# A change to a kernel

A Trainium2 kernel in Tile. Each change is traced through the code before it is run; then its result is given, and at the end why.

## The inputs

From the reference program:

~~~python
D_MODEL = 1024
BATCH = 1
SEQ = 256
DEPTH = 1
DEC_BATCH = 1
DEC_SEQ = 256
PAST_LEN = 128
N_META = 16
GRID_W = 64
CONV_WIDTH = 512
CONV_GROUPS = 8
CONV_KERNEL = 3
N_HEADS = 8
N_KV_HEADS = 2
Q_PER_KV = N_HEADS // N_KV_HEADS
HEAD_DIM = 64
AXIS_DIM = HEAD_DIM // 2
ROPE_THETA = 10000.0
Q_BLOCK = 128
ATTN_WIDTH = N_HEADS * HEAD_DIM
KV_WIDTH = N_KV_HEADS * HEAD_DIM
MIX_WIDTH = CONV_WIDTH + ATTN_WIDTH
IN_WIDTH = 3 * CONV_WIDTH + ATTN_WIDTH + 2 * KV_WIDTH
IN_SPLITS = [CONV_WIDTH, 2 * CONV_WIDTH, 3 * CONV_WIDTH,
             3 * CONV_WIDTH + ATTN_WIDTH, 3 * CONV_WIDTH + ATTN_WIDTH + KV_WIDTH]
PEER_HEADS = 8
PEER_NKEYS = 128
PEER_EXPERTS = PEER_NKEYS * PEER_NKEYS
PEER_QDIM = 256
PEER_HALF = PEER_QDIM // 2
PEER_TOPK = 16
PEER_CHUNK = 256
EPS = 1e-6
kernel_name = 'hymba_conv_gqa_peer_encoder'
_drawn_inputs = setup_inputs
def setup_inputs(seed: int = 0) -> dict:
    key = jax.random.key(seed)
    ks = jax.random.split(key, 16)
    nrm = jax.random.normal
    f32 = jnp.float32
    return {
        'x_prompt': nrm(ks[0], (BATCH, SEQ, D_MODEL), f32),
        'x_sample': nrm(ks[1], (DEC_BATCH, DEC_SEQ, D_MODEL), f32),
        'meta_tokens': nrm(ks[2], (N_META, D_MODEL), f32),
        'norm_mix_g': 1.0 + 0.05 * nrm(ks[3], (DEPTH, D_MODEL), f32),
        'w_in': nrm(ks[4], (DEPTH, D_MODEL, IN_WIDTH), f32) * D_MODEL ** -0.5,
        'conv_w': nrm(ks[5], (DEPTH, CONV_KERNEL, CONV_WIDTH), f32) * CONV_KERNEL ** -0.5,
        'q_norm_g': 1.0 + 0.05 * nrm(ks[6], (DEPTH, HEAD_DIM), f32),
        'k_norm_g': 1.0 + 0.05 * nrm(ks[7], (DEPTH, HEAD_DIM), f32),
        'conv_out_g': 1.0 + 0.05 * nrm(ks[8], (DEPTH, CONV_WIDTH), f32),
        'attn_out_g': 1.0 + 0.05 * nrm(ks[9], (DEPTH, ATTN_WIDTH), f32),
        'w_out': nrm(ks[10], (DEPTH, MIX_WIDTH, D_MODEL), f32) * MIX_WIDTH ** -0.5,
        'norm_ffn_g': 1.0 + 0.05 * nrm(ks[11], (DEPTH, D_MODEL), f32),
        'peer_wq': nrm(ks[12], (DEPTH, D_MODEL, PEER_HEADS * PEER_QDIM), f32) * D_MODEL ** -0.5,
        'peer_subkeys': nrm(ks[13], (DEPTH, PEER_HEADS, 2, PEER_NKEYS, PEER_HALF), f32) * PEER_HALF ** -0.5,
        'peer_u': nrm(ks[14], (DEPTH, PEER_EXPERTS, D_MODEL), f32) * D_MODEL ** -0.5,
        'peer_v': nrm(ks[15], (DEPTH, PEER_EXPERTS, D_MODEL), f32) * 0.25,
    }
def setup_inputs(seed=0):
    import zlib
    import numpy as np
    out = dict(_drawn_inputs(seed))
    spreads = {}
    factors = {}
    for name, (base, spread) in spreads.items():
        noise = np.random.default_rng([zlib.crc32(name.encode()), seed]).standard_normal(out[name].shape)
        drawn = base * np.exp(spread * noise) if base else spread * noise
        out[name] = __import__('jax').numpy.asarray(drawn.astype(out[name].dtype))
    for name, factor in factors.items():
        out[name] = (out[name] * factor).astype(out[name].dtype)
    return out
~~~

## The kernel

This version passes the check below. Parts that the changes do not touch are left out, as marked.

~~~python
from contextlib import ExitStack
import concourse.bass as bass
import concourse.tile as tile
from concourse import mybir
from concourse.masks import make_identity
from concourse._compat import with_exitstack
F32 = mybir.dt.float32
F32R = mybir.dt.float32r
F16 = mybir.dt.float16
U32 = mybir.dt.uint32
AF = mybir.ActivationFunctionType
ALU = mybir.AluOpType
AX = mybir.AxisListType
PSUM = bass.MemoryType.PSUM
DRAM = bass.MemoryType.DRAM
P = 128
D = 1024
NC = 8
NT = 4
SEQ = 256
NM = 16
LK = NM + SEQ
EPS = 1e-6
NEG = -3.0e38
KTOP = 16
PH = 8
STARTS = [0, 16, 24, 29, 33, 36, 38, 40, 42, 43, 44, 45, 46, 47, 48, 49]
NCAND = 50
TD = 384
GSH = float(2 ** 14)
ST = 64
NST = TD // ST
JG = 8
OC = 8
RA = 56
RPH = 3
RPD = 3
HB = {"u": 2, "v": 3}
RB = {"u": 2, "v": 3}
GP2 = 0
GBUF = 5
GEND = 2
GLA = 2
WF = 3.0
@with_exitstack
def encoder_layer(ctx: ExitStack, tc: tile.TileContext, xp, xs_, meta, vec, w_in, w_out, wq,
                  skT, qkg, gffn, rope, iota16, dec, u_t, u_n, v_n, yp, ys, tap=None):
    nc = tc.nc
    act = nc.scalar
    dve = nc.vector
    pool = nc.gpsimd
    pe = nc.tensor
    if tap is None:
        tap = lambda *a: None
    def sb(name, bufs, side="left"):
        return tc.tile_pool(name=name, bufs=bufs, side=side, reuse_waits="tile")
    def ps(name, bufs):
        return tc.tile_pool(name=name, bufs=bufs, space=PSUM, reuse_waits="tile")
    cst = ctx.enter_context(sb("cst", 1))
    drm = ctx.enter_context(tc.tile_pool(name="drm", bufs=1, space=DRAM))
    h = cst.tile([P, NT, D], F32, name="h")
    def load_x(t):
        nc.sync.dma_start(h[:, t, :], (xp, xs_)[t // 2][(t % 2) * P:(t % 2 + 1) * P, :])
    load_x(0)
    ident = cst.tile([P, P], F32, name="ident")
    make_identity(nc, ident)
    ident16 = cst.tile([P, P], F16, name="ident16")
    dve.tensor_copy(ident16, ident)
    vecs = cst.tile([P, 36], F32, name="vecs")
    gmix = vecs[:, 0:8]
# ... lines 71 to 74 left out
    xg = cst.tile([P, D], F32, name="xg")
    mhalf = cst.tile([P, 16], F32, name="mhalf")
    pool.memset(mhalf, -0.5)
    NTD = TD // P
    T0 = NT - NTD
    def rms_scale(stats, src, col, tmp):
        act.activation(tmp, src, AF.Square, accum_out=stats[:, col:col + 1])
    def rsqrt(out, stats, n, scale):
        dve.tensor_scalar(stats, stats, scale, EPS, op0=ALU.mult, op1=ALU.add)
        pool.tensor_tensor(out, stats, mhalf[:stats.shape[0], :n], op=ALU.pow)
    def split_ps(hi, lo, psrc, g):
        act.activation(hi, psrc, AF.Copy, scale=g)
        dve.scalar_tensor_tensor(lo, psrc, g, hi.bitcast(F32), op0=ALU.mult, op1=ALU.subtract)
    with ExitStack() as p1:
        wp = p1.enter_context(sb("wp", 2))
        cat = p1.enter_context(sb("cat", 1))
        catT = [cat.tile([P, NC, 512], F32R, name=f"catT{i}") for i in range(2)]
# ... lines 92 to 97 left out
        def weights(src, s, eng, pool_=None):
            raw = wp.tile([P, NC, 256], F32, tag="wraw", name="wraw")
            eng.dma_start(raw, src[:, s])
            hi = wp.tile([P, NC, 256], F32R, tag="whi", name="whi")
            lo = wp.tile([P, NC, 256], F32R, tag="wlo", name="wlo")
            act.activation(hi, raw, AF.Copy)
            dve.tensor_tensor(lo, raw, hi.bitcast(F32), op=ALU.subtract)
            return hi, lo
        p1x = ExitStack()
        xtp = p1x.enter_context(sb("xtp", 1))
        xT = [xtp.tile([P, NC, 2, LK], F32R, name=f"xT{i}") for i in range(2)]
# ... lines 109 to 111 left out
        mt = tmp.tile([P, D], F32, tag="pr", name="mt", bufs=1)[:NM]
# ... lines 113 to 115 left out
        qg = one.tile([P, 4, 64], F32, name="qg")
        nc.sync.dma_start(qg, bass.AP(tensor=qkg.tensor, offset=qkg.offset, ap=[[0, P], [64, 4], [1, 64]]))
        rp = tmp.tile([P, 2, 2, 64], F32, tag="yn", name="rp")
        nc.sync.dma_start(rp, rope)
        def norm_x(t, ss):
            stat = tmp.tile([P, 1], F32, tag="stat", name="stat")
            rsqrt(stat, ss, 1, 1.0 / D)
            x = tmp.tile([P, D], F32, tag="xs", name="xs")
            dve.tensor_scalar(x, h[:, t, :], stat, None, op0=ALU.mult)
            return x
        def norm_T(dst, x, g):
            for c4 in range(2):
                pt = pst.tile([P, 4, P], F32, tag="tr", name="pt")
                for cc in range(4):
                    c = 4 * c4 + cc
                    pe.transpose(pt[:, cc, :], x[:, c * P:(c + 1) * P], ident)
                for cc in range(4):
                    c = 4 * c4 + cc
                    split_ps(dst(0, c), dst(1, c), pt[:, cc], g[:, c:c + 1])
        ss1 = tmp.tile([P, NT], F32, tag="ss1", name="ss1")
        for t in range(NT):
            sq = tmp.tile([P, D], F32, tag="sq", name="sq", bufs=1)
            rms_scale(ss1, h[:, t, :], t, sq)
            norm_T(lambda i, c: xT[i][:, c, t // 2, NM + (t % 2) * P:NM + (t % 2 + 1) * P], norm_x(t, ss1[:, t:t + 1]), gmix)
            if t == 1:
                mstat = one.tile([NM, 2], F32, name="mstat")
                sq = tmp.tile([P, D], F32, tag="sq", name="sq", bufs=1)
# ... lines 143 to 145 left out
                pm = pst.tile([P, NC, NM], F32, tag="tr", name="pm")
                for c in range(NC):
                    pe.transpose(pm[:, c, :], mt[:, c * P:(c + 1) * P], ident[:NM, :NM])
                mg = tmp.tile([P, NC, NM], F32, tag="kd", name="mg")
                dve.tensor_tensor(mg, pm, gmix[:, :, None].to_broadcast([P, NC, NM]), op=ALU.mult)
                for s in range(2):
                    act.activation(xT[0][:, :, s, 0:NM], mg, AF.Copy)
                    dve.tensor_tensor(xT[1][:, :, s, 0:NM], mg, xT[0][:, :, s, 0:NM].bitcast(F32), op=ALU.subtract)
        tap("xT0", xT[0].bitcast(F32))
        tap("xT1", xT[1].bitcast(F32))
        rt = one.tile([P, 2, 4, 64], F32, name="rt")
# ... lines 157 to 159 left out
        qT = one.tile([P, 4, 512], F32, tag="qT", name="qT")
        kT = one.tile([P, 2, 2, LK], F32, name="kT")
        v_sb = one.tile([P, NT, P], F32, name="v_sb")
        vm = one.tile([NM, P], F32, name="vm")
        vblk = one.tile([P, 8, 64], F32, name="vblk")
        pool.memset(vblk, 0.0)
        def mm3(out, st_, mv, lo_first=False):
            n = 0
            for c in range(NC):
                for a, b in ((0, 0), (0, 1), (1, 0)):
                    pe.matmul(out, st_(a, c), mv(b, c), start=(n == 0), stop=(n == 3 * NC - 1))
                    n += 1
        def normrope(pq, nh, qt, kind, name):
            n = nh * 64
            view = pq.rearrange("p (h d) -> p h d", d=64)
            sq = tmp.tile([P, D], F32, tag="sq", name="sq", bufs=1)
            act.activation(sq[:, :n], pq, AF.Square)
            stat = tmp.tile([P, 8], F32, tag="qst", name="qst")
            dve.tensor_reduce(stat[:, :nh], sq[:, :n].rearrange("p (h d) -> p h d", d=64), axis=AX.X, op=ALU.add)
            rsqrt(stat[:, 4:4 + nh], stat[:, :nh], nh, 1.0 / 64)
            a = tmp.tile([P, nh, 64], F32, tag="ra", name="ra")
            b = tmp.tile([P, nh, 64], F32, tag="rb", name="rb")
            dve.tensor_tensor(a, view, rt[:, qt:qt + 1, kind, :].to_broadcast([P, nh, 64]), op=ALU.mult)
            v5 = pq.rearrange("p (h a f d) -> p h a f d", a=2, f=2, d=16)
            b5 = b.rearrange("p h (a f d) -> p h a f d", a=2, f=2)
            s5 = rt[:, qt:qt + 1, kind + 1, :].rearrange("p o (a f d) -> p o a f d", a=2, f=2)
# ... lines 186 to 189 left out
            dve.tensor_tensor(a, a, stat[:, 4:4 + nh, None].to_broadcast([P, nh, 64]), op=ALU.mult)
            return a
        def k_T(a, rows, dst):
            pk = pst.tile([P, 2, P], F32, tag="tr", name="pk")
            for kv in range(2):
                kd = tmp.tile([P, 2, 64], F32, tag="kd", name="kd")
                dve.tensor_copy(kd[:rows], a[:rows, kv:kv + 1, :].to_broadcast([rows, 2, 64]))
                pe.transpose(pk[:, kv, :rows], kd[:rows].rearrange("p a d -> p (a d)"), ident[:rows, :rows])
            for d_ in dst:
                act.activation(d_, pk[:, :, :rows], AF.Copy)
        w2 = w_kv
        for t in (0, 1, -1, 2, 3):
            pk = psm.tile([P, 256], F32, tag="mm", name="pkv")
            if t < 0:
                mm3(pk, lambda a, c: xT[a][:, c, 0, 0:P], lambda b, c: w2[b][:, c, :])
                sq = tmp.tile([P, D], F32, tag="sq", name="sq", bufs=1)
                act.activation(sq[:NM, :P], pk[:NM, :P], AF.Square)
                stat = tmp.tile([P, 8], F32, tag="qst", name="qst")
                dve.tensor_reduce(stat[:NM, :2], sq[:NM, :P].rearrange("p (h d) -> p h d", d=64), axis=AX.X, op=ALU.add)
                rsqrt(stat[:NM, 4:6], stat[:NM, :2], 2, 1.0 / 64)
                a = tmp.tile([P, 4, 64], F32, tag="ra", name="ra")
# ... lines 211 to 213 left out
                k_T(a, NM, [kT[:, :, 0, 0:NM], kT[:, :, 1, 0:NM]])
                act.activation(vm, pk[:NM, P:256], AF.Copy)
                for hd in range(8):
                    nc.sync.dma_start(vblk[hd * NM:(hd + 1) * NM, hd, :], vm[:, (hd // 4) * 64:(hd // 4) * 64 + 64])
            else:
                s, qt = t // 2, t % 2
                mm3(pk, lambda a, c: xT[a][:, c, s, NM + qt * P:NM + (qt + 1) * P], lambda b, c: w2[b][:, c, :])
                a = normrope(pk[:, :P], 2, qt, 2, "k")
                k_T(a, P, [kT[:, :, s, NM + qt * P:NM + (qt + 1) * P]])
                act.activation(v_sb[:, t, :], pk[:, P:256], AF.Copy)
        for sl in range(2):
            hi, lo = weights(w_in, 1 + sl, nc.sync)
            w2 = (hi, lo)
            for t in range(NT):
                s, qt = t // 2, t % 2
                pq = psm.tile([P, 256], F32, tag="mm", name="pq")
                mm3(pq, lambda a, c: xT[a][:, c, s, NM + qt * P:NM + (qt + 1) * P], lambda b, c: w2[b][:, c, :])
                a = normrope(pq, 4, qt, 0, "q")
                pt = pst.tile([P, 2, P], F32, tag="tr", name="ptq")
                av = a.rearrange("p h d -> p (h d)")
                for i in range(2):
                    pe.transpose(pt[:, i, :], av[:, i * P:(i + 1) * P], ident)
                act.activation(qT[:, 2 * sl:2 * sl + 2, t * P:(t + 1) * P], pt, AF.Copy, scale=0.125)
        tap("qT", qT)
        tap("kT", kT)
        tap("vblk", vblk)
        def attention(t):
            s = t // 2
            pr = tmp.tile([P, 8, LK], F32, tag="pr", name="pr", bufs=1)
            sm = tmp.tile([P, 4, 8], F32, tag="sm", name="sm")
            pv = psv.tile([P, 8, 64], F32, tag="pv", name="pv")
            for hd in range(8):
                o = (hd % 2) * 64
                psc = pss.tile([P, LK], F32, tag="sc", name="psc")
                pe.matmul(psc, qT[o:o + 64, hd // 2, t * P:(t + 1) * P], kT[o:o + 64, hd // 4, s, :], start=True, stop=True)
                dve.tensor_reduce(sm[:, 1, hd:hd + 1], psc, axis=AX.X, op=ALU.max, negate=True)
                act.activation(pr[:, hd, :], psc, AF.Exp, bias=sm[:, 1, hd:hd + 1],
                               accum_out=sm[:, 2, hd:hd + 1])
            pmt = pst.tile([P, P], F32, tag="tr", name="pmt")
            prm = tmp.tile([P, 8, NM], F32, tag="prm", name="prm")
            dve.tensor_copy(prm, pr[:, :, 0:NM])
            pe.transpose(pmt, prm.rearrange("p h m -> p (h m)"), ident)
            pms = tmp.tile([P, P], F32, tag="pms", name="pms")
            act.activation(pms, pmt, AF.Copy)
            pe.matmul(pv.rearrange("p h d -> p (h d)"), pms, vblk.rearrange("p h d -> p (h d)"),
                      start=True, stop=False, skip_group_check=True)
            for h2 in range(4):
                pt = pst.tile([P, 2, 2, P], F32, tag="tr", name="ptp")
                for a in range(2):
                    for b in range(2):
                        pe.transpose(pt[:, a, b, :], pr[:, 2 * h2 + a, NM + b * P:NM + (b + 1) * P], ident)
                pT = tmp.tile([P, 2, 2, P], F32, tag="pT", name="pT")
                act.activation(pT, pt, AF.Copy)
                for b in range(2):
                    for a in range(2):
                        hd = 2 * h2 + a
                        kv = hd // 4
                        pe.matmul(pv[:, hd, :], pT[:, a, b, :], v_sb[:, 2 * s + b, kv * 64:(kv + 1) * 64],
                                  start=False, stop=(b == 1), skip_group_check=True)
            return pv, sm
        def attention_out(t, pv, sm):
            sq = tmp.tile([P, D], F32, tag="sq", name="sq", bufs=1)
            act.activation(sq[:, :512], pv, AF.Square)
            st2 = tmp.tile([P, 4, 8], F32, tag="st2", name="st2")
            dve.tensor_reduce(st2[:, 0], sq[:, :512].rearrange("p (h d) -> p h d", d=64), axis=AX.X, op=ALU.add)
            dve.reciprocal(st2[:, 1], sm[:, 2])
            dve.tensor_tensor(st2[:, 0], st2[:, 0], st2[:, 1], op=ALU.mult)
            dve.tensor_tensor(st2[:, 0], st2[:, 0], st2[:, 1], op=ALU.mult)
            rsqrt(st2[:, 2], st2[:, 0], 8, 1.0 / 64)
            dve.tensor_tensor(st2[:, 3], st2[:, 2], st2[:, 1], op=ALU.mult)
            yn = tmp.tile([P, 8, 64], F32, tag="yn", name="yn")
            dve.tensor_tensor(yn, pv, st2[:, 3, :, None].to_broadcast([P, 8, 64]), op=ALU.mult)
            pt = pst.tile([P, 4, P], F32, tag="tr", name="pty")
            ynf = yn.rearrange("p h d -> p (h d)")
            for i in range(4):
                pe.transpose(pt[:, i, :], ynf[:, i * P:(i + 1) * P], ident)
            for i in range(4):
                split_ps(catT[0][:, 4 + i, t * P:(t + 1) * P], catT[1][:, 4 + i, t * P:(t + 1) * P], pt[:, i, :], ag[:, i:i + 1])
        ones_b = one.tile([P, 2], F32, name="ones_b")
# ... lines 293 to 295 left out
        ycv = one.tile([P, 4, 512], F32, name="ycv")
        cst_ps = []
        wsl = {}
        def conv_w(n):
            sl = n // 2
            if sl not in wsl:
                wsl[sl] = weights(w_in, 3 + sl, nc.sync)
            return wsl[sl], (n % 2) * P
        def conv_chunk(i):
            cb = []
            for which in range(3):
                w2, o = conv_w(3 * i + which)
                for s in range(2):
                    n = 258 if which < 2 else 256
                    pc = psm.tile([P, 258], F32, tag="mm", name="pc")
                    mm3(pc[:, :n], lambda a, c: w2[a][:, c, o:o + P], lambda b, c: xT[b][:, c, s, LK - n:LK])
                    if which == 0:
                        cs = tmp.tile([P, 258], F32, tag="cs", name="cs")
                        act.activation(cs, pc, AF.Copy)
                        cb.append(cs)
                    elif which == 1:
                        u = tmp.tile([P, 258], F32, tag="u", name="u")
                        dve.tensor_tensor(u[:, 0:257], pc[:, 1:258], cb[s][:, 1:258], op=ALU.mult)
                        pool.memset(u[:, 257:258], 0.0)
                        y = tmp.tile([P, 256], F32, tag="cy", name="cy")
                        act.activation(y, u[:, 1:257], AF.Copy, scale=cw[:, i, 1:2])
                        dve.scalar_tensor_tensor(y, u[:, 0:256], cw[:, i, 0:1], y, op0=ALU.mult, op1=ALU.add)
                        dve.scalar_tensor_tensor(y, u[:, 2:258], cw[:, i, 2:3], y, op0=ALU.mult, op1=ALU.add)
                        cb[s] = y
                    else:
                        dve.tensor_tensor(ycv[:, i, s * SEQ:(s + 1) * SEQ], pc[:, :256], cb[s], op=ALU.mult)
        sel = one.tile([2, 2, 64], F32, name="sel")
        dve.tensor_copy(sel, ident[0:2, 0:2, None].to_broadcast([2, 2, 64]))
        def conv_norm(i):
            sq = tmp.tile([P, D], F32, tag="sq", name="sq", bufs=1)
            act.activation(sq[:, :512], ycv[:, i, :], AF.Square)
            pc = pst.tile([P, NT, 2], F32, tag="tr", name="pcs")
            for t in range(NT):
                pe.matmul(pc[:, t, :], sq[:, t * P:(t + 1) * P], ones_b, start=True, stop=True)
            cstat = tmp.tile([P, 2, NT, 2], F32, tag="cstat", name="cstat")
            dve.tensor_scalar(cstat[:, 0], pc, 1.0 / 64, EPS, op0=ALU.mult, op1=ALU.add)
            pool.tensor_tensor(cstat[:, 1], cstat[:, 0], mhalf[:, 0:8].rearrange("p (t a) -> p t a", a=2), op=ALU.pow)
            pcr = pst.tile([2, NT, P], F32, tag="tr", name="pcr")
            for t in range(NT):
                pe.transpose(pcr[:, t, :], cstat[:, 1, t, :], ident)
            crT = tmp.tile([2, 512], F32, tag="crT", name="crT", bufs=1)
            act.activation(crT, pcr.rearrange("p t q -> p (t q)"), AF.Copy)
            pb = pst.tile([P, 512], F32, tag="tr", name="pb")
            pe.matmul(pb, sel.rearrange("p a d -> p (a d)"), crT, start=True, stop=True)
            yn = tmp.tile([P, 512], F32, tag="yn", name="cyn")
            dve.scalar_tensor_tensor(yn, pb, cg[:, i:i + 1], ycv[:, i, :], op0=ALU.mult, op1=ALU.mult)
            act.activation(catT[0][:, i, :], yn, AF.Copy)
            dve.tensor_tensor(catT[1][:, i, :], yn, catT[0][:, i, :].bitcast(F32), op=ALU.subtract)
        for i in range(4):
            o = attention(i)
            if i:
                conv_norm(i - 1)
            conv_chunk(i)
            attention_out(i, *o)
        conv_norm(3)
        tap("catT0", catT[0].bitcast(F32))
        tap("catT1", catT[1].bitcast(F32))
        p1x.close()
        ss2 = one.tile([P, NT, 4], F32, name="ss2")
        for sl in range(4):
            w2 = weights(w_out, sl, nc.sync)
            for t in range(NT):
                po = psm.tile([P, 256], F32, tag="mm", name="po")
                mm3(po, lambda a, c: catT[a][:, c, t * P:(t + 1) * P], lambda b, c: w2[b][:, c, :])
                hs = h[:, t, sl * 256:(sl + 1) * 256]
                dve.tensor_tensor(hs, po, hs, op=ALU.add)
                sq = tmp.tile([P, D], F32, tag="sq", name="sq", bufs=1)
                act.activation(sq[:, :256], hs, AF.Square, accum_out=ss2[:, t, sl:sl + 1])
        tap("h", h)
        gf = one.tile([P, D], F32, tag="qT", name="gf")
# ... lines 371 to 374 left out
        xn0 = [xz.tile([P, NC, P], F32R, name=f"xz{i}") for i in range(2)]
        xf = [xnp.tile([P, NC, TD], F32R, name=f"xn{i}") for i in range(2)]
        for t in range(NT):
            sst = tmp.tile([P, 2], F32, tag="sst", name="sst")
            dve.tensor_reduce(sst[:, 0:1], ss2[:, t], axis=AX.X, op=ALU.add)
            rsqrt(sst[:, 1:2], sst[:, 0:1], 1, 1.0 / D)
            x = xg if t < T0 else tmp.tile([P, D], F32, tag="xs", name="xs")
            dve.scalar_tensor_tensor(x, h[:, t, :], sst[:, 1:2], gf, op0=ALU.mult, op1=ALU.mult)
            for c4 in range(2):
                pt = pst.tile([P, 4, P], F32, tag="tr", name="pt")
                for cc in range(4):
                    c = 4 * c4 + cc
                    pe.transpose(pt[:, cc, :], x[:, c * P:(c + 1) * P], ident)
                sl = slice(4 * c4, 4 * c4 + 4)
                o = (t - T0) * P
                hi, lo = (xn0[i][:, sl, :] if t < T0 else xf[i][:, sl, o:o + P] for i in range(2))
                act.activation(hi, pt, AF.Copy)
                dve.tensor_tensor(lo, pt, hi.bitcast(F32), op=ALU.subtract)
    selp = ctx.enter_context(sb("sel", 1))
    gate_all = selp.tile([P, NT, P], F32, name="gate_all")
    idx_i = selp.tile([P, NT, P], F16, name="idx_i")
    idx_j = selp.tile([P, NT, P], F16, name="idx_j")
    eidx = selp.tile([P, P], U32, name="eidx")
# ... lines 398 to 400 left out
    gdram = drm.tile([NST, P, P, ST], F32, name="gdram")
    rdram = drm.tile([P, RA, TD], F32, name="rdram")
    pe_mark = [None]
    def table(pool_, raw, j, kind, src):
        if j // 2 not in raw:
            r = pool_.tile([P, 2, D], F32, tag=kind + "raw", name=kind + "raw", bufs=RB[kind])
            nc.sync.dma_start(r, src[:, (j // 2) * 2:(j // 2) * 2 + 2])
            raw[j // 2] = r
        r = raw[j // 2][:, j % 2, :]
        hi = pool_.tile([P, D], F32R, tag=kind + "hi", name=kind + "hi", bufs=HB[kind])
        lo = pool_.tile([P, D], F32R, tag=kind + "lo", name=kind + "lo", bufs=HB[kind])
        act.activation(hi, r, AF.Copy)
        dve.tensor_tensor(lo, r, hi.bitcast(F32), op=ALU.subtract)
        return hi, lo
    uraw = {}
    def s_block(j):
        w2 = table(upool, uraw, j, "u", u_t)
        p = pS.tile([P, TD], F32, tag="S", name="pSj")
        n = 0
        for c in range(NC):
            for a, b in ((0, 0), (0, 1), (1, 0)):
                i = pe.matmul(p, w2[a][:, c * P:(c + 1) * P], xf[b][:, c, :], start=(n == 0), stop=(n == 3 * NC - 1))
                n += 1
        pe_mark[0] = i
        gl = apool.tile([P, TD], F32, tag="gl", name="gl")
        act.activation(gl, p, AF.Gelu)
        return gl
    ra_next = [0]
    def ra_block():
        j = ra_next[0]
        ra_next[0] += 1
        gl = s_block(j)
        act.dma_start(rdram[:, j, :], gl)
    GB = 16
    g_state = dict(u=0, v=0)
    pending = []
    def gather_issue():
        u, v = g_state["u"], g_state["v"]
        if u < P and u < v + 2 * GB:
            kind, k = "u", u
        elif v < P:
            kind, k = "v", v
        else:
            return
        g_state[kind] += 1
        r = ga.tile([P, D], F32, tag="g", name="grow")
        i = pool.indirect_dma_start(out=r, out_offset=None, in_=(u_n if kind == "u" else v_n),
                                    in_offset=bass.IndirectOffsetOnAxis(ap=eidx[:, k:k + 1], axis=0))
        if pe_mark[0] is not None:
            tc.add_manual_dep(i.ins, pe_mark[0].ins.name,
                              mybir.DependencyInfo(mybir.DependencyClass.Sync, mybir.DependencyReason.DATA),
                              reason="pace")
        pending.append((kind, k, r))
    def gather_use(n, after=None):
        for _ in range(min(n, len(pending))):
            kind, k, r = pending.pop(0)
            if kind == "u":
                i = dve.scalar_tensor_tensor(r, r, 1.0, xg, op0=ALU.mult, op1=ALU.mult, accum_out=dots[:, k:k + 1])
            else:
                i = dve.scalar_tensor_tensor(h[:, 0, :], r, aw[:, k:k + 1], h[:, 0, :], op0=ALU.mult, op1=ALU.add)
            if after is not None:
                tc.add_manual_dep(i.ins, after.ins.name,
                                  mybir.DependencyInfo(mybir.DependencyClass.NoSync, mybir.DependencyReason.DATA),
                                  reason="order")
            if kind == "u" and k % GB == GB - 1:
                sl = slice(k - GB + 1, k + 1)
                act.activation(aw[:, sl], dots[:, sl], AF.Gelu)
                dve.tensor_tensor(aw[:, sl], aw[:, sl], gate_all[:, 0, sl], op=ALU.mult)
    with ExitStack() as p2:
        psq = p2.enter_context(ps("psq", 2))
        psn = p2.enter_context(ps("psn", 2))
        psg = p2.enter_context(ps("psg", 2))
        with ExitStack() as p2a:
            tk = p2a.enter_context(sb("tk", 1))
            t2 = p2a.enter_context(sb("t2", 2))
            sk = tk.tile([P, 16, P], F32, name="sk")
            act.dma_start(sk, skT)
            dc = tk.tile([P, 3, 16, 16], F16, name="dc")
            act.dma_start(dc, dec)
            sv = tk.tile([P, NT, 16, KTOP], F32, name="sv")
            si = tk.tile([P, NT, 16, KTOP], U32, name="si")
            cv = tk.tile([P, NT, PH, KTOP], F32, name="cv")
            cp = tk.tile([P, NT, PH, KTOP], U32, name="cp")
            gs = tk.tile([P, NT, PH], F32, name="gs")
            scores = [tk.tile([P, NTD, P], F32, name=f"sc{i}") for i in range(16)]
            def top16(vals, idxs, src, n, tag):
                dve.max(vals[:, 0:8], src)
                dve.max_index(idxs[:, 0:8], vals[:, 0:8], src)
                s2 = t2.tile([P, n], F32, tag=tag, name=tag)
                dve.match_replace(s2, vals[:, 0:8], src, NEG)
                dve.max(vals[:, 8:16], s2)
                dve.max_index(idxs[:, 8:16], vals[:, 8:16], s2)
            def keys_top(hd, t):
                for hp in (2 * hd, 2 * hd + 1):
                    top16(sv[:, t, hp], si[:, t, hp], scores[hp][:, t - T0, :], P, "s2")
            def pairs_top(hd, ta, tb):
                n_t = tb - ta
                cd = t2.tile([P, NT, NCAND], F32, tag="cd", name="cd")[:, :n_t]
                s0 = sv[:, ta:tb, 2 * hd, :]
                s1 = sv[:, ta:tb, 2 * hd + 1, :]
                for a in range(5):
                    n = 16 // (a + 1)
                    o = STARTS[a]
                    dve.tensor_tensor(cd[:, :, o:o + n], s0[:, :, a:a + 1].to_broadcast([P, n_t, n]), s1[:, :, 0:n], op=ALU.add)
                dve.tensor_tensor(cd[:, :, 36:42].rearrange("p t (a b) -> p t a b", b=2),
                                  s0[:, :, 5:8, None].to_broadcast([P, n_t, 3, 2]),
                                  s1[:, :, None, 0:2].to_broadcast([P, n_t, 3, 2]), op=ALU.add)
                dve.tensor_tensor(cd[:, :, 42:50], s0[:, :, 8:16], s1[:, :, 0:1].to_broadcast([P, n_t, 8]), op=ALU.add)
                for t in range(ta, tb):
                    top16(cv[:, t, hd], cp[:, t, hd], cd[:, t - ta], NCAND, "c2")
            def gates(t):
                ge_ = gate_all[:, t].rearrange("p (h k) -> p h k", k=KTOP)
                dve.tensor_tensor(ge_, cv[:, t], cv[:, t, :, 0:1].to_broadcast([P, PH, KTOP]), op=ALU.subtract)
                act.activation(gate_all[:, t], gate_all[:, t], AF.Exp)
                dve.tensor_reduce(gs[:, t], ge_, axis=AX.X, op=ALU.add)
                dve.reciprocal(gs[:, t], gs[:, t])
                dve.tensor_tensor(ge_, ge_, gs[:, t, :, None].to_broadcast([P, PH, KTOP]), op=ALU.mult)
            def lookup(mask, tab2, out):
                w = t2.tile([P, PH, 16, 16], F16, tag="lk", name="lk", bufs=1)
                if tab2 is None:
                    dve.tensor_tensor(w.rearrange("p h a k -> p h (a k)"), mask.rearrange("p h a k -> p h (a k)"),
                                      dc[:, 1:2].rearrange("p o a k -> p o (a k)").to_broadcast([P, PH, 256]), op=ALU.mult)
                else:
                    dve.tensor_tensor(w.rearrange("p h a (k r) -> p (h a) k r", r=2),
                                      mask.rearrange("p h a (k r) -> p (h a) k r", r=2),
                                      tab2.rearrange("p h a r -> p (h a) r")[:, :, None, :].to_broadcast([P, PH * 16, 8, 2]),
                                      op=ALU.mult)
                n = 8
                while n > 1:
                    dve.tensor_tensor(w[:, :, 0:n, :], w[:, :, 0:n, :], w[:, :, n:2 * n, :], op=ALU.add)
                    n //= 2
                dve.tensor_tensor(out, w[:, :, 0, :], w[:, :, 1, :], op=ALU.add)
            def decode(t):
                s16 = t2.tile([P, 16, KTOP], F16, tag="s16", name="s16", bufs=1)
                dve.tensor_copy(s16, si[:, t])
                c16 = t2.tile([P, PH, KTOP], F16, tag="c16", name="c16", bufs=1)
                dve.tensor_copy(c16, cp[:, t])
                s4 = s16.rearrange("p (h q) k -> p h q k", q=2)
                di = t2.tile([P, PH, KTOP, 2], F16, tag="di", name="di", bufs=1)
                dj = t2.tile([P, PH, KTOP, 2], F16, tag="dj", name="dj", bufs=1)
# ... lines 541 to 544 left out
                mk = t2.tile([P, PH, 16, 16], F16, tag="mk", name="mk", bufs=1)
# ... lines 546 to 548 left out
                b16 = t2.tile([P, PH, KTOP], F16, tag="b16", name="b16", bufs=1)
                lookup(mk, None, b16)
                dve.tensor_tensor(b16, c16, b16, op=ALU.subtract)
                mk2 = t2.tile([P, PH, 16, 16], F16, tag="mk", name="mk2", bufs=1)
                dve.tensor_tensor(mk2, b16[:, :, None, :].to_broadcast([P, PH, 16, 16]),
                                  dc[:, 2:3].to_broadcast([P, PH, 16, 16]), op=ALU.is_equal)
                lookup(mk2, dj, idx_j[:, t].rearrange("p (h k) -> p h k", k=KTOP))
                if t < T0:
                    dve.scalar_tensor_tensor(eidx, idx_i[:, t], 128.0, idx_j[:, t], op0=ALU.mult, op1=ALU.add)
            with sb("wp2", 2) as wp:
                for hd in range(PH):
                    raw = wp.tile([P, NC, 256], F32, tag="wraw", name="qraw")
                    nc.sync.dma_start(raw, wq[:, hd])
                    hi = wp.tile([P, NC, 256], F32R, tag="whi", name="qhi")
                    lo = wp.tile([P, NC, 256], F32R, tag="wlo", name="qlo")
                    act.activation(hi, raw, AF.Copy)
                    dve.tensor_tensor(lo, raw, hi.bitcast(F32), op=ALU.subtract)
                    w2 = (hi, lo)
                    p0 = psg.tile([P, 256], F32, tag="g", name="p0")
                    n = 0
                    for c in range(NC):
                        for a, b in ((0, 0), (0, 1), (1, 0)):
                            pe.matmul(p0, xn0[a][:, c, :], w2[b][:, c, :], start=(n == 0), stop=(n == 3 * NC - 1))
                            n += 1
                    q0 = t2.tile([P, 256], F32, tag="q0", name="q0", bufs=1)
                    act.activation(q0, p0, AF.Copy)
                    p0t = psg.tile([P, 2, P], F32, tag="g", name="p0t")
                    for pp in range(2):
                        pe.transpose(p0t[:, pp, :], q0[:, pp * P:(pp + 1) * P], ident)
                    q0t = t2.tile([P, 2, P], F32, tag="q0t", name="q0t", bufs=1)
                    act.activation(q0t, p0t, AF.Copy)
                    p0s = psg.tile([P, 2, P], F32, tag="g", name="p0s")
                    for pp in range(2):
                        pe.matmul(p0s[:, pp, :], q0t[:, pp, :], sk[:, 2 * hd + pp, :], start=True, stop=True)
                    for pp in range(2):
                        top16(sv[:, 0, 2 * hd + pp], si[:, 0, 2 * hd + pp], p0s[:, pp, :], P, "s2")
                    pairs_top(hd, 0, T0)
                    for pp in range(2):
                        hp = 2 * hd + pp
                        pq = psq.tile([P, TD], F32, tag="q", name="pqq")
                        n = 0
                        for c in range(NC):
                            for a, b in ((0, 0), (0, 1), (1, 0)):
                                pe.matmul(pq, w2[a][:, c, pp * P:(pp + 1) * P], xf[b][:, c, :], start=(n == 0), stop=(n == 3 * NC - 1))
                                n += 1
                        qs = t2.tile([P, TD], F32, tag="qs", name="qs")
                        act.activation(qs, pq, AF.Copy)
                        pn = psn.tile([P, NTD, P], F32, tag="n", name="pn")
                        for t in range(NTD):
                            pe.matmul(pn[:, t, :], qs[:, t * P:(t + 1) * P], sk[:, hp, :], start=True, stop=True)
                        act.activation(scores[hp], pn, AF.Copy)
                ra_block()
                ra_block()
            xzp.__exit__(None, None, None)
            ga = ctx.enter_context(sb("ga", GBUF, "right"))
            dots = ga.tile([P, P], F32, name="dots", bufs=1)
            aw = ga.tile([P, P], F32, name="aw", bufs=1)
            for hd in range(PH):
                for t in range(T0, NT):
                    keys_top(hd, t)
                pairs_top(hd, T0, NT)
                for q in range(RPH):
                    ra_block()
                    if GP2 and q % GP2 == 0:
                        gather_use(1)
                        gather_issue()
            for t in range(T0, NT):
                gates(t)
            for t in (1, 2, 3, 0):
                if t < T0:
                    gates(t)
                decode(t)
# ... lines 621 to 628 left out
        io = og.tile([P, P], F16, name="io")
        act.dma_start(io, iota16)
        iv = io.rearrange("p (a r) -> p a r", r=2)
        v4 = lambda x: x.rearrange("p t (a r) -> p t a r", r=2)
        ra0 = ra_next[0]
        for s in range(NST):
            t = T0 + (s * ST) // P
            if (s * ST) % P == 0:
                pi = psn.tile([P, 2, P], F16, tag="n", name="pi")
                pe.transpose(pi[:, 0, :], idx_i[:, t], ident16)
                pe.transpose(pi[:, 1, :], idx_j[:, t], ident16)
                pg = psq.tile([P, P], F32, tag="q", name="pg")
                pe.transpose(pg, gate_all[:, t], ident)
                glf = og.tile([P, P], F32, tag="glf", name="glf", bufs=2)
                dup = og.tile([P, 4, P, 2], F16, tag="dup", name="dup", bufs=2)
# ... lines 644 to 648 left out
            gst = oh.tile([P, P, ST], F32, tag="gst", name="gst")
            for o in range(ST // OC):
                t0 = (s * ST) % P + o * OC
                oi = oh.tile([P, OC, P], F16, tag="oi", name="oi")
                oj = oh.tile([P, OC, P], F16, tag="oj", name="oj")
                gh = oh.tile([P, OC, P], F16, tag="gh", name="gh")
                gl = oh.tile([P, OC, P], F16, tag="gl16", name="gl16")
                sl4 = lambda k: dup[:, k, t0:t0 + OC, None, :].to_broadcast([P, OC, 64, 2])
                ib = iv[:, None, :, :].to_broadcast([P, OC, 64, 2])
                dve.tensor_tensor(v4(oi), sl4(0), ib, op=ALU.is_equal)
                dve.tensor_tensor(v4(oj), sl4(1), ib, op=ALU.is_equal)
                dve.tensor_tensor(v4(gh), v4(oj), sl4(2), op=ALU.mult)
                if (o % 4) < GLA:
                    for q in range(OC):
                        act.activation(gl[:, q, :], oj[:, q, :], AF.Copy, scale=glf[:, t0 + q:t0 + q + 1])
                else:
                    dve.tensor_tensor(v4(gl), v4(oj), sl4(3), op=ALU.mult)
                for q in range(OC // 4):
                    pg = psg.tile([P, 4, P], F32, tag="g", name="pgm")
                    for r in range(4):
                        k = 4 * q + r
                        pe.matmul(pg[:, r, :], oi[:, k, :], gh[:, k, :], start=True, stop=False)
                        pe.matmul(pg[:, r, :], oi[:, k, :], gl[:, k, :], start=False, stop=True)
                    tt = o * OC + 4 * q
                    act.activation(gst[:, :, tt:tt + 4].rearrange("p j t -> p t j"), pg, AF.Copy, scale=1.0 / GSH)
                want = ra0 + (RA - ra0) * (s * (ST // OC) + o + 1) // (NST * (ST // OC))
                while ra_next[0] < want:
                    ra_block()
                    if GP2 and ra_next[0] % GP2 == 0:
                        gather_use(1)
                        gather_issue()
            nc.sync.dma_start(gdram[s], gst)
    vp = ctx.enter_context(sb("vp", 2))
    gp = ctx.enter_context(sb("gp", 2))
    pacc = ctx.enter_context(ps("pacc", 1))
    acc = [[pacc.tile([P, 512], F32, name=f"acc{t}_{q}") for q in range(2)] for t in range(NTD)]
    vraw = {}
    vn3 = v_n.rearrange("(i j) d -> i j d", j=P)
    nra = RA // JG
    fresh = list(range(nra, P // JG))
    ra_g = list(range(nra))
    gorder = []
    while fresh or ra_g:
        k = -(-len(fresh) // (len(ra_g) + 1))
        for _ in range(k):
            gorder.append(fresh.pop(0))
        if ra_g:
            gorder.append(ra_g.pop(0))
    order = [g * JG + jj for g in gorder for jj in range(JG)]
    gls = {}
# ... lines 699 to 701 left out
    def prep(n):
        while ahead[0] < min(n, P):
            j = order[ahead[0]]
            ahead[0] += 1
            if j < RA:
                if j % 4 == 0:
                    r = gp.tile([P, 4, TD], F32, tag="rin", name="rin")
                    nc.sync.dma_start(r, rdram[:, j:j + 4, :])
                    rin[j // 4] = r
                gls[j] = rin[j // 4][:, j % 4, :]
            else:
                gls[j] = s_block(j)
# ... lines 714 to 716 left out
    total = 2 * P - g_state["u"] - g_state["v"]
    weight = [1.0 if j < RA else WF for j in order]
    wsum = sum(weight[:P - GEND])
    for step in range(P):
        j = order[step]
        g = j // JG
        if step % JG == 0:
            gt = gp.tile([P, NST, JG, ST], F32, tag="gt", name="gt")
# ... lines 725 to 728 left out
        v2 = table(vp, vraw, j, "v", vn3)
        gl = gls.pop(j)
        a = vp.tile([P, TD], F32, tag="a", name="a", bufs=2)
        dve.tensor_tensor(a.rearrange("p (s t) -> p s t", t=ST), gl.rearrange("p (s t) -> p s t", t=ST), gt[:, :, j % JG, :], op=ALU.mult)
        ah = vp.tile([P, TD], F32R, tag="ah", name="ah", bufs=3)
        al = vp.tile([P, TD], F32R, tag="al", name="al", bufs=3)
        act.activation(ah, a, AF.Copy)
        last_dve = dve.tensor_tensor(al, a, ah.bitcast(F32), op=ALU.subtract)
        first, last = step == 0, step == P - 1
        for t in range(NTD):
            for n, (x, y) in enumerate(((ah, 0), (ah, 1), (al, 0))):
                for q in range(2):
                    i = pe.matmul(acc[t][q], x[:, t * P:(t + 1) * P], v2[y][:, q * 512:(q + 1) * 512],
                                  start=first and n == 0, stop=last and n == 2, skip_group_check=True)
        pe_mark[0] = i
# ... lines 744 to 751 left out
        for _ in range(n):
# ... lines 753 to 766 left out
    def vecT(a):
        return a.reshape(-1, P).T
# ... lines 769 to 774 left out
    def wl(a):
        return c(a.reshape(NC, P, -1, 256).transpose(1, 2, 0, 3))
# ... lines 777 to 803 left out
def kernel(**inputs):
# ... lines 805 to 809 left out
    for name, a in layout(**inputs).items():
        a = np.ascontiguousarray(a)
        arrays["in_" + name] = a
        args[name] = nc.dram_tensor("in_" + name, a.shape, mybir.dt.from_np(a.dtype), kind="ExternalInput").ap()
    for name in ("yp", "ys"):
        args[name] = nc.dram_tensor("out_" + name, (SEQ, D), F32, kind="ExternalOutput").ap()
# ... lines 816 to 820 left out
~~~

## The check

Each version is built for the chip and then run in the instruction-level simulator with its race detector on. The run must end, and the outputs must be finite and agree with the reference within bounds. A version can fail by a data race, a semaphore race, a deadlock, NaN or inf, wrong values, a read of memory that it has not written, or a refusal by the build. The simulator fills memory that was never written with NaN and refuses most reads of bytes that still belong to an earlier tile. Tile gives a tile its slot at its first write; tiles of one tag take their slots in the order in which the code first writes them, while other ready work may be reordered; a deadlock over slots is found when the kernel is built.

## Change 1, to the kernel above

~~~diff
--- before.py
+++ after.py
@@ -37,11 +37,11 @@
 RPD = 3
 HB = {"u": 2, "v": 3}
 RB = {"u": 2, "v": 3}
-GP2 = 0
+GP2 = 4
 GBUF = 5
 GEND = 2
-GLA = 2
-WF = 3.0
+GLA = 1
+WF = 4.0
 @with_exitstack
 def encoder_layer(ctx: ExitStack, tc: tile.TileContext, xp, xs_, meta, vec, w_in, w_out, wq,
                   skT, qkg, gffn, rope, iota16, dec, u_t, u_n, v_n, yp, ys, tap=None):
~~~

### Trace

1. The hunk alters three module constants.
   - `GP2 = 0` becomes 4. This enables `gather_use(1)` and `gather_issue()` at two sites: the `for q in range(RPH)` loop, and the `while ra_next[0] < want` loop. Objects touched: `eidx` [128,128] U32, tag "g" in pool `ga` (5 slots), `dots`, `aw`, `xg`, `pending`, `g_state`.
   - `GLA = 2` becomes 1. This affects the producer of `gl` (tag "gl16") and its reads of `dup` row 3 and `glf`.
   - `WF = 3.0` becomes 4.0. This affects `weight` and `wsum`.

2. First site, run by hand. `RPH` is 3, so q is 0, 1, 2, and `GP2 and q % GP2 == 0` holds only at q=0. That gives one call pair per head, eight in all. At hd=0, `pending` is empty, so `gather_use(1)` runs `range(min(1, 0))` and does nothing, unless unseen code added rows; no printed line before this calls `gather_issue`. Then `gather_issue()` sees u=0, v=0. `u < P and u < v + 2 * GB` is true, so kind is "u" and k is 0.

3. Operands of that first gather. `r = ga.tile([P, D], ...)` is the output, and `ga` and `dots` exist, since both are created just above the hd loop. The source is `u_n`. The offset is `eidx[:, k:k + 1]`, a [128,1] column of U32. Who writes column 0 before this point?

4. The printed writer of `eidx` is in `decode`: `if t < T0: dve.scalar_tensor_tensor(eidx, idx_i[:, t], 128.0, idx_j[:, t], ...)`. NTD is 3 and T0 is 1, so only `decode(0)` writes it. The calls stand in `for t in (1, 2, 3, 0):`, after the whole hd loop, and t=0 is the last of the four. Nothing earlier in the printed code calls `decode`. The first loop does only `top16(sv[:, 0, ...])` and `pairs_top(hd, 0, T0)` for tile 0, which fill `sv`, `si`, `cv` and `cp`, not `eidx`.

5. Could an unseen line initialise it? Lines 398 to 400 follow the `eidx` allocation. Names used later without a printed definition include `upool`, `apool` and `pS`, so those three lines have pools to define. This is not proof, and their text is not shown. Even a preset would not hold the expert indices: the column would be a placeholder when head 0 gathers.

6. Could dependency tracking delay the gather until `decode(0)`? The gather is traced before the write, so the relation is write after read: the write waits for the gather, not the reverse. The added dependency on `pe_mark[0]` orders it after a matmul of `ra_block`, which has nothing to do with `eidx`. So the eight gathers k=0..7 all read columns that no printed instruction has written. NaN-filled bytes taken as U32 also exceed the 16384 rows of `u_n`.

7. Consumption. At hd=1, `gather_use(1)` pops k=0 and computes `dots[:, 0:1]` from row `r` times `xg`. `xg` was filled in the t=0 trip of the norm loop, so that operand is sound. Seven are consumed by hd=7. The `k % GB == GB - 1` branch needs k=15, so `gate_all[:, 0]` is not read prematurely here. At most two rows are live, within 5 slots.

8. Second site. After two blocks plus 24, `ra0` is 26. `want` climbs to 56 over 48 steps, and calls come at 28, 32, up to 56: eight more. These follow `decode(0)`, so `eidx` is written by then. If k=15 is consumed there, `gates(0)` has already run. Fault-free as printed, although lines 621 to 628 are unseen.

9. `GLA = 1`. For `o % 4 < 1`, o=0 and 4 go to ScalarE; the other six go to `v4(oj) * sl4(3)`. Is `dup` row 3 filled? The old setting already used it for o=2, 3, 6, 7 over the same `dup`, whose token columns are filled per tile. For s=0, o=1 reads columns 8..15 of the same tile; for s=1 they are 72..79. The output is F16 in SBUF with the same shape, so the operands are legal. The values are the low gate part either way.

10. `WF = 4.0`. It is a weight in a pacing sum. `total` subtracts what `g_state` records, so earlier issues are counted. The consumer at lines 744 to 766 is left out and carries no verdict.

11. Weighing. The `GLA` and `WF` edits show no fault. The `GP2` edit makes the head-0 gather take its offsets from `eidx` ahead of its sole printed writer, on every schedule, before any output exists. A read of unwritten memory is expected first. Wrong rows would be the form only if an unseen line preset `eidx`, and a build complaint about reading an unplaced tile is a lesser possibility.

Verdict before the run: it reads memory that it has not written, or goes out of bounds (chance of passing: 4 in 100).

### Result

The version read memory that it had not written, or went out of bounds.

~~~text
RuntimeError: Attempt to read data for sbuf tensor eidx_2711 (id: 260) accessed memory that's potentially conflicting with
  - wraw_2488 (line 99, id: 238)
~~~

## Trying a fix

Steps 4 and 6 found this fault: the gathers enabled by `GP2 = 4` read `eidx_2711` (id 260) unwritten, over bytes of `wraw_2488` (line 99, id 238). Tile 0's `gates` and `decode` must precede the head loop; their inputs are complete, so both gather sites can stay.

~~~diff
--- before.py
+++ after.py
@@ -604,4 +604,7 @@
             dots = ga.tile([P, P], F32, name="dots", bufs=1)
             aw = ga.tile([P, P], F32, name="aw", bufs=1)
+            for t in range(T0):
+                gates(t)
+                decode(t)
             for hd in range(PH):
                 for t in range(T0, NT):
@@ -616,7 +619,6 @@
                 gates(t)
             for t in (1, 2, 3, 0):
-                if t < T0:
-                    gates(t)
-                decode(t)
+                if t >= T0:
+                    decode(t)
                 for q in range(RPD):
                     ra_block()
~~~

`decode(0)` now writes all of `eidx` before the first gather, from `si` and `cp` of tile 0, which the preceding head loop completes. Later decodes leave `eidx` alone. The two printed sites issue sixteen rows and consume fifteen, with at most two live in five slots. The scratch tiles keep their tags and counts. The remaining risk is the left-out gather lines, which now likely start with a row pending; that seems the smaller weight. Chance of passing: 77 in 100.

The patched version passed the check.

The run confirms that the early gathers pass once tile 0's `gates` and `decode` precede them; the patched version was not run on a chip. This cures the fault and gives up no part of the change: all three constants and both gather sites stay, and only tile 0's `gates` and `decode` move. Of these two, only `decode(0)` had to precede the head loop: `gates(0)` does not write `eidx`, and the uses in that loop end at k=6, while `gate_all[:, 0]` is first read at k=15. "issue sixteen rows and consume fifteen" is false: the context of the patch's second hunk prints `for q in range(RPD):` over `ra_block()` inside the loop over four tiles, which adds twelve blocks, so `ra0` is at least 38. If the lines still left out add no blocks or gathers, the second site is called at 40, 44, 48, 52 and 56, and the two sites issue thirteen rows and consume twelve; eight issues and seven uses at the first site are certain. Lines 623 to 628 and parts of `decode` are not printed, and for them only the run speaks.

## Why change 1 failed

A tile must be written, in the order of the code, before it is read: tracking makes a read wait for earlier writes, never for one that the code issues later. That a tile must be written before it is read comes from the stated check and the message. Before the change, `GP2 = 0` alone protected these lines.

On a chip the result would be wrong too (not run): stale float weight bits are not the expert row numbers of `u_n`, and `dots` would be wrong.

The trace in hindsight. Steps 3, 4 and 6 decided it. Step 6 is false in "NaN-filled bytes taken as U32": the message shows bytes still held by an earlier tile. Its ordering argument holds.

Step 8 is false in "`ra0` is 26" and in "eight more": with the twelve blocks of the `RPD` loop, `ra0` is at least 38 and the second site is called at most five times. Its point that those calls follow `decode(0)` holds. Step 5's account of the three unseen lines is a guess; the result shows that no write to `eidx` had covered the bytes that were read. The patched version keeps `GLA = 1` and `WF = 4.0` and passes, which supports steps 9 and 10. No second fault showed.

To carry over. When a constant switches on a prefetch or gather inside an earlier loop, find the write of its index tile and check that the code issues that write before the first gather; dependency tracking does not wait for a later write.
